# A change to a kernel

A Trainium2 kernel in Tile. Each change is traced through the code before it is run; then its result is given, and at the end why.

## The inputs

From the reference program:

~~~python
D_MODEL = 1024
BATCH = 1
SEQ = 1024
DEPTH = 1
ATT_HEADS = 8
HEAD_DIM = 64
D_ATT = ATT_HEADS * HEAD_DIM
Q_BLOCK = 128
ATT_SCALE = HEAD_DIM ** -0.5
FORGET_BIAS_MEAN = 2.0
D_CONV = 256
CONV_WIDTH = 31
POOL_WINDOWS = (2, 4, 8, 16)
N_POOL = len(POOL_WINDOWS)
POOL_GROUP = 64
D_POOL = N_POOL * POOL_GROUP
D_MIX = D_ATT + D_CONV + D_POOL
D_IN = 3 * D_ATT + ATT_HEADS + 2 * D_CONV + D_POOL
D_FF = 2816
FFN_CONV_WIDTH = 3
EPS = 1e-6
NEG = -1e30
DA_HEADS = 4
DA_QK = DA_HEADS * 2 * HEAD_DIM
DA_V = DA_HEADS * 2 * HEAD_DIM
NA_HEADS = 8
NA_W = NA_HEADS * HEAD_DIM
GRID_W = 64
NA_ROWS = 8
NA_COLS = 16
D_FF_2 = int(math.ceil(8 * D_MODEL / 3 / 256) * 256)
IN_COLS = 2 * DA_QK + DA_V + 3 * NA_W + 2 * D_MODEL
NEG_2 = -1e30
_drawn_inputs = setup_inputs
def setup_inputs(seed=0):
    out = dict(first_inputs(seed))
    for name, value in second_inputs(seed + 1).items():
        if name != "x":
            out[name + "_2"] = value
    return out
def setup_inputs(seed=0):
    import zlib
    import numpy as np
    out = dict(_drawn_inputs(seed))
    spreads = {}
    factors = {'norm1_g': 2.802,
     'q_norm_g': 8.0,
     'k_norm_g': 8.0,
     'conv_ln_g': 12.213,
     'conv_ln_b': 11.513,
     'norm2_g': 3.092,
     'lambda_q1_2': 8.0,
     'subln_w_2': 23.155,
     'rpb_2': 25.915,
     'post_mix_w_2': 19.899,
     'pre_ffn_w_2': 13.922,
     'post_ffn_w_2': 27.422,
     'conv_dw_b': 4.28}
    for name, (base, spread) in spreads.items():
        noise = np.random.default_rng([zlib.crc32(name.encode()), seed]).standard_normal(out[name].shape)
        drawn = base * np.exp(spread * noise) if base else spread * noise
        out[name] = __import__('jax').numpy.asarray(drawn.astype(out[name].dtype))
    for name, factor in factors.items():
        out[name] = (out[name] * factor).astype(out[name].dtype)
    return out
~~~

## The kernel

This version passes the check below. Parts that the changes do not touch are left out, as marked.

~~~python
from contextlib import ExitStack
import numpy as np
import concourse.bass as bass
import concourse.tile as tile
from concourse import mybir
from concourse.masks import make_identity
F32 = mybir.dt.float32
F32R = mybir.dt.float32r
AF = mybir.ActivationFunctionType
ALU = mybir.AluOpType
AX = mybir.AxisListType
PSUM = bass.MemoryType.PSUM
DRAM = bass.MemoryType.DRAM
P = 128
S = 1024
D = 1024
NB = S // P
# ... lines 18 to 31 left out
CAUSAL = [(0, i + 1) for i in range(NB)]
NEIGH = [(0, 4), (0, 4), (0, 5), (1, 5), (2, 5), (3, 5), (4, 4), (4, 4)]
def shape_constants():
# ... lines 35 to 41 left out
    ok = np.repeat(np.tile(col_in[:, None, :], (1, 2, 1))[:, None], 12, axis=1)
# ... lines 43 to 53 left out
            inv[g * 64:(g + 1) * 64, j, 16] = 1.0 / w
    return {
        "c_alibi": np.ascontiguousarray(alibi, dtype=np.float32),
# ... lines 57 to 62 stand in the diff
        self.probe = probe or (lambda name, ap: None)
        self.stop = stop
        e = ctx.enter_context
        self.cpool = e(tc.tile_pool(name="consts", bufs=1))
        self.small = e(tc.tile_pool(name="small", bufs=6))
        self.dram = e(tc.tile_pool(name="dram", bufs=1, space=DRAM))
# ... lines 69 to 74 stand in the diff
            kw["space"] = space
        return self.tc.tile_pool(**kw)
    def bufs_of(self, tag):
        b = {"fa": 2, "up": 3}.get(tag)
        return {} if b is None else {"bufs": b}
    def n(self, base):
        self.uid += 1
        return f"{base}_{self.uid}"
    def sm(self, w=1, tag="st", bufs=None):
        return self.small.tile([P, w], F32, tag=f"{tag}{w}", name=self.n(tag), bufs=bufs)
    def mm(self, out, lhsT, rhs, start, stop):
        self.nc.tensor.matmul(out, lhsT, rhs, start=start, stop=stop)
    def mm3(self, out, lh, ll, rh, rl, start, stop):
        self.mm(out, lh, rh, start, False)
        self.mm(out, lh, rl, False, False)
        self.mm(out, ll, rh, False, stop)
# ... lines 91 to 96 left out
        raw = self.wpool.tile([P, 1024], F32, tag="wr", name=self.n("wr"), bufs=2)
# ... lines 98 to 103 left out
    def load_cols(self, W, col, nk=8, k0=0, w=P, **kw):
        n = nk * w
        hi, lo = self.load_w([(lambda r: r[:, :n].rearrange("p (k m) -> p k m", k=nk),
                               W[k0 * P:(k0 + nk) * P, col:col + w].rearrange("(k p) m -> p k m", p=P))],
                             n=n, **kw)
        return (hi.rearrange("p (k m) -> p k m", k=nk), lo.rearrange("p (k m) -> p k m", k=nk))
    def rsqrt(self, ms, scale, w=1):
# ... lines 111 to 117 left out
        t = self.cpool.tile([P, D], F32, tag="gB", name=self.n("gB"), bufs=1)
        self.nc.sync.dma_start(out=t, in_=vec.partition_broadcast(P))
        return t
    def new_hT(self):
        hi = [self.hpool.tile([P, 8, 512], F32R, tag="hTh", name=self.n("hTh")) for _ in range(2)]
        lo = [self.hpool.tile([P, 8, 512], F32R, tag="hTl", name=self.n("hTl")) for _ in range(2)]
        return hi, lo
    def norm_T(self, i, src, gB, hT, pool, ps, xtag="xs", ttag="tr"):
        nc = self.nc
        xs = pool.tile([P, D], F32, tag=xtag, name=self.n("xs"), **self.bufs_of(xtag))
        ms = self.sm(1, "ms")
        nc.scalar.activation(out=xs, in_=src, func=AF.Square, accum_out=ms)
        r = self.rsqrt(ms, 1.0 / D)
        nc.vector.scalar_tensor_tensor(out=xs, in0=src, scalar=r, in1=gB, op0=ALU.mult, op1=ALU.mult)
        hf, b4 = divmod(i, 4)
        for c4 in range(2):
            tr = ps.tile([P, 512], F32, tag=ttag, name=self.n("tr"), **self.bufs_of(ttag))
            for c in range(4):
                nc.tensor.transpose(tr[:, c * P:(c + 1) * P], xs[:, (c4 * 4 + c) * P:(c4 * 4 + c + 1) * P], self.ident)
            dst = (slice(None), slice(c4 * 4, c4 * 4 + 4), slice(b4 * P, b4 * P + P))
            tv = tr.rearrange("p (c t) -> p c t", c=4)
            nc.scalar.copy(out=hT[0][hf][dst], in_=tv)
            nc.vector.tensor_tensor(out=hT[1][hf][dst], in0=tv, in1=hT[0][hf][dst].bitcast(F32), op=ALU.subtract)
    def lin_b(self, ps, w, hT, half, nk=8, k0=0, m=P):
        hi, lo = w
        for k in range(nk):
            self.mm3(ps, hi[:, k, :m], lo[:, k, :m], hT[0][half][:, k0 + k, :], hT[1][half][:, k0 + k, :],
                     k == 0, k == nk - 1)
    def lin_a(self, ps, ws, hT, blk):
# ... lines 147 to 149 left out
        for hi, lo in ws:
            for j in range(hi.shape[1]):
                xh, xl = hT[0][hf][:, k, sl], hT[1][hf][:, k, sl]
                self.mm(ps, xh, hi[:, j, :], k == 0, False)
                self.mm(ps, xh, lo[:, j, :], False, False)
                self.mm(ps, xl, hi[:, j, :], False, k == 7)
                k += 1
    def consts(self):
        nc, I, c = self.nc, self.I, self.cpool
        self.ident = c.tile([P, P], F32, tag="ident", name="ident")
# ... lines 160 to 165 stand in the diff
        self.vT = c.tile([P, nrow], F32, tag="vT", name="vT")
# ... lines 167 to 173 stand in the diff
                nc.sync.dma_start(out=st[o:o + r, :], in_=I[name].rearrange("o (r p) -> (o r) p", p=P))
                self.vcol[name] = o
                o += r
            for name in ("q_norm_g", "k_norm_g"):
                for j in range(2):
# ... lines 179 to 185 stand in the diff
            nc.sync.dma_start(out=cd, in_=I["conv_dw_w"][0])
            for j in range(2):
                nc.tensor.transpose(tp[:, 64 + j * 32:64 + j * 32 + 31], cd[:, j * P:(j + 1) * P], self.ident[:31, :31])
            nc.vector.tensor_copy(self.dwT, tp[:, 64:128].rearrange("p (j t) -> p j t", j=2)[:, :, :31])
            fd = sp.tile([2 * NF, 3, P], F32, tag="fd", name="fd")
            nc.sync.dma_start(out=fd, in_=I["ffn_dw_w"][0].rearrange("j (c p) -> c j p", p=P))
            for j in range(3):
                nc.tensor.transpose(tp[:, 128 + j * 64:128 + j * 64 + 2 * NF], fd[:, j, :], self.ident[:2 * NF, :2 * NF])
            nc.vector.tensor_copy(self.fdw, tp[:, 128:320].rearrange("p (j c) -> p j c", j=3)[:, :, :2 * NF])
        q = self.vcol["q_norm_g"]
        nc.vector.tensor_scalar(out=self.vT[:, q:q + 1], in0=self.vT[:, q:q + 1], scalar1=-0.125, scalar2=None, op0=ALU.mult)
        s = self.vcol["subln_w_2"]
        li = 1.0 - (0.8 - 0.6)
        nc.vector.tensor_scalar(out=self.vT[:, s:s + 1], in0=self.vT[:, s:s + 1], scalar1=li, scalar2=None, op0=ALU.mult)
    def vec(self, name, j=0):
        o = self.vcol[name] + j
# ... lines 202 to 209 stand in the diff
        else:
            nc.scalar.activation(out=nh, in_=ps_tile, func=AF.Identity, scale=scale)
            nc.vector.scalar_tensor_tensor(out=nl, in0=ps_tile, scalar=scale, in1=nh.bitcast(F32),
                                           op0=ALU.mult, op1=ALU.subtract)
        cs = slice(half * 512, half * 512 + 512)
        nc.sync.dma_start(out=dst[0, :, cs], in_=nh.bitcast(F32))
        nc.sync.dma_start(out=dst[1, :, cs], in_=nl.bitcast(F32))
    def load_stacks(self, pool, qd, kd, lane, bufs=2):
        nc = self.nc
        out = []
        for tag, src in (("QS", (qd[0], qd[1])), ("KH", (kd[0], kd[0])), ("KL", (kd[1], kd[1]))):
            t = pool.tile([P, S], F32R, tag=tag, name=self.n(tag), bufs=bufs)
            for j in range(2):
                nc.sync.dma_start(out=t[j * 64:(j + 1) * 64, :].bitcast(F32), in_=src[j][lane:lane + 64, :])
            out.append(t)
        return out
    def score_rows(self, st, qb, kb0, nb, in1, t, ps):
        nc = self.nc
        QS, KH, KL = st
# ... lines 229 to 235 stand in the diff
            self.mm(sc[:, :nn], q, KL[:, k0:k0 + nn], False, True)
            for a, b, ap in in1(b0 * P, b0 * P + nn):
                m2 = self.sm(1, "mx")
                nc.vector.tensor_tensor_reduce(out=t[:, a:b], in0=sc[:, a - b0 * P:b - b0 * P], in1=ap,
                                               op0=ALU.add, op1=ALU.min, scale=1.0, scalar=m, accum_out=m2)
                m = m2
        s = self.sm(1, "sum")
        nc.scalar.activation(out=t[:, :nb * P], in_=t[:, :nb * P], func=AF.Exp, scale=-1.0, bias=m, accum_out=s)
        return s
# ... lines 245 to 256 stand in the diff
                    nc.gpsimd.tensor_scalar(out=t[:, :nb * P], in0=t[:, :nb * P], scalar1=r, scalar2=1.0,
                                            op0=ALU.mult, op1=ALU.mult)
                    ts[qb] = t
                q0 = 2 * j
                kbs = sorted({k for qb in ts for k in range(spans[qb][0], sum(spans[qb]))})
                pieces = []
                for kb in kbs:
                    qs = [qb for qb in (q0, q0 + 1) if spans[qb][0] <= kb < sum(spans[qb])]
# ... lines 265 to 267 left out
                for pc in pieces:
                    if used + len(pc[1]) > 4:
                        banks.append(cur)
                        cur, used = [], 0
                    cur.append(pc)
                    used += len(pc[1])
                banks.append(cur)
                first = True
                for bk in banks:
                    tr = ps.tile([P, 512], F32, tag="tr", name=self.n("tr"))
                    o = 0
                    for kb, qs in bk:
                        for qb in qs:
                            c = (kb - spans[qb][0]) * P
                            nc.tensor.transpose(tr[:, o * P:(o + 1) * P], ts[qb][:, c:c + P], self.ident)
# ... lines 283 to 286 left out
                    nc.scalar.copy(out=ph[:, :w], in_=tr[:, :w])
                    nc.vector.tensor_tensor(out=pl[:, :w], in0=tr[:, :w], in1=ph[:, :w].bitcast(F32), op=ALU.subtract)
                    o = 0
                    for kb, qs in bk:
                        c0 = (j % 2) * 256 + (qs[0] - q0) * P
                        n = len(qs) * P
                        last = (kb, qs) == pieces[-1]
                        self.mm(pv[:, c0:c0 + n], V[:, kb, :], ph[:, o * P:o * P + n], first, False)
                        self.mm(pv[:, c0:c0 + n], V[:, kb, :], pl[:, o * P:o * P + n], False, last)
# ... lines 296 to 305 stand in the diff
        nh = 256 // hd
        for b2 in range(4):
            pt = ps.tile([P, 512], F32, tag="mm", name=self.n("mm"))
            for b in range(2):
                self.lin_a(pt[:, b * 256:(b + 1) * 256], ws, hT, b2 * 2 + b)
            vs = pool.tile([P, 2 * nh, 2, hd], F32R, tag="vst", name=self.n("vst"), bufs=1)
            pv = pt.rearrange("p (g e) -> p g e", e=hd)
            nc.scalar.copy(out=vs[:, :, 0, :], in_=pv)
            nc.vector.tensor_tensor(out=vs[:, :, 1, :], in0=pv, in1=vs[:, :, 0, :].bitcast(F32), op=ALU.subtract)
            for h in range(nh):
# ... lines 316 to 321 stand in the diff
        dr = self.dram
        hT = self.new_hT()
        self.mixD = dr.tile([8, P, S], F32, tag="mixD", name="mixD")
        qD = dr.tile([4, 2, P, S], F32, tag="qD", name="qD")
        kD = dr.tile([4, 2, P, S], F32, tag="kD", name="kD")
        vD = dr.tile([8, P, NB, P], F32, tag="vD", name="vD")
# ... lines 328 to 352 stand in the diff
                        V = pb.tile([P, NB, P], F32R, tag="V", name=self.n("V"))
                        nc.sync.dma_start(out=V.bitcast(F32), in_=vD[h])
                        cB = pb.tile([P, S], F32, tag="cB", name=self.n("cB"))
                        nc.sync.dma_start(out=cB, in_=cumD[h].partition_broadcast(P))
                        cG = pb.tile([P, NB, P], F32, tag="cG", name=self.n("cG"))
# ... lines 358 to 360 left out
                        def in1(qb, cB=cB, cG=cG):
                            def f(a, b):
                                d = qb * P
                                r = []
                                if a < min(b, d):
                                    r.append((a, min(b, d), cB[:, a:min(b, d)]))
                                if b > d:
# ... lines 368 to 375 stand in the diff
        nc.sync.dma_start(out=raw, in_=W[:, 1536:1544].rearrange("(k p) m -> p k m", p=P))
        hi = pc.tile([P, 8, 8], F32R, tag="fgh", name="fgh")
        lo = pc.tile([P, 8, 8], F32R, tag="fgl", name="fgl")
        self.split(raw, hi, lo)
        bf = pc.tile([8, 1], F32, tag="bf", name="bf")
        nc.sync.dma_start(out=bf, in_=self.I["b_f"].rearrange("o h -> h o"))
        z = pc.tile([8, S], F32, tag="fz", name="fz")
        for h in range(2):
# ... lines 384 to 389 stand in the diff
        nc.scalar.activation(out=e, in_=a, func=AF.Exp, scale=-1.0)
        u = pc.tile([8, S], F32, tag="fu", name="fu")
        nc.vector.tensor_scalar(out=u, in0=e, scalar1=1.0, scalar2=None, op0=ALU.add)
        nc.scalar.activation(out=a, in_=u, func=AF.Ln)
        nc.vector.scalar_tensor_tensor(out=e, in0=u, scalar=-1.0, in1=e, op0=ALU.add, op1=ALU.subtract)
        nc.scalar.activation(out=u, in_=a, func=AF.Exp, scale=-1.0)
        nc.vector.tensor_tensor(out=e, in0=e, in1=u, op=ALU.mult)
        nc.vector.tensor_tensor(out=a, in0=a, in1=e, op=ALU.subtract)
        nc.vector.scalar_tensor_tensor(out=z, in0=z, scalar=0.0, in1=a, op0=ALU.min, op1=ALU.subtract)
# ... lines 399 to 428 stand in the diff
            for b2 in range(2):
                tr = ps.tile([P, 512], F32, tag="tr", name=self.n("tr"))
                for b in range(2):
                    for j in range(2):
                        c = h * 512 + (b2 * 2 + b) * P
                        nc.tensor.transpose(tr[:, (b * 2 + j) * P:(b * 2 + j + 1) * P], acc[j][:, c:c + P], self.ident)
                for b in range(2):
                    sl = tr[:, b * 256:(b + 1) * 256]
# ... lines 437 to 441 left out
                    nc.vector.tensor_scalar(out=xn[:, b2 * 2 + b, :], in0=sl, scalar1=mv[:, 0:1], scalar2=r,
                                            op0=ALU.subtract, op1=ALU.mult)
            hs = []
            for j in range(2):
                tr = ps.tile([P, 512], F32, tag="tr", name=self.n("tr"))
                for b in range(4):
                    nc.tensor.transpose(tr[:, b * P:(b + 1) * P], xn[:, b, j * P:(j + 1) * P], self.ident)
                s = pc.tile([P, 512], F32, tag=f"hs{j}", name=self.n("hs"))
                nc.scalar.activation(out=s, in_=tr, func=AF.Silu, scale=self.vec("conv_ln_g", j), bias=self.vec("conv_ln_b", j))
                hs.append(s)
            for m in range(2):
                pt = ps.tile([P, 512], F32, tag="mm", name=self.n("mm"))
                for j in range(2):
                    self.mm(pt, pw[:, j, m * P:(m + 1) * P], hs[j], j == 0, j == 1)
# ... lines 456 to 461 stand in the diff
        nc.sync.dma_start(out=inv, in_=I["c_pool_inv"].rearrange("p (j t) -> p j t", j=2))
        wp = pc.tile([P, 2, P], F32, tag="wp", name="wp")
        nc.vector.memset(wp, 0.0)
        for j in range(2):
            for g in range(2):
                nc.sync.dma_start(out=wp[g * 64:(g + 1) * 64, j, g * 64:(g + 1) * 64], in_=I["pool_w"][0, 2 * j + g])
        Z = 16
        for j in range(2):
            w = self.load_cols(W, 2056 + j * P)
            u = pc.tile([P, Z + S], F32, tag="pu", name=self.n("pu"))
            nc.vector.memset(u[:, 0:Z], 0.0)
            for h in range(2):
# ... lines 474 to 479 stand in the diff
                nx = pc.tile([P, Z + S], F32, tag=("ps0", "ps1")[i % 2], name=self.n("psm"))
                nc.vector.memset(nx[:, 0:Z], 0.0)
                pr = sums[width]
                nc.gpsimd.tensor_tensor(out=nx[:, Z:], in0=pr[:, Z:], in1=pr[:, Z - width:Z + S - width], op=ALU.add)
                width *= 2
                sums[width] = nx
            dd = pc.tile([P, S], F32, tag="pd", name=self.n("pd"))
            for g in range(2):
                sl = slice(g * 64, (g + 1) * 64)
                sw = sums[WINDOWS[2 * j + g]]
                nc.vector.tensor_tensor(out=dd[sl, 0:16], in0=sw[sl, Z:Z + 16], in1=inv[sl, j, 0:16], op=ALU.mult)
                nc.vector.tensor_tensor(out=dd[sl, 0:16], in0=dd[sl, 0:16], in1=u[sl, Z:Z + 16], op=ALU.subtract)
                nc.vector.scalar_tensor_tensor(out=dd[sl, 16:], in0=sw[sl, Z + 16:], scalar=inv[sl, j, 16:17],
                                               in1=u[sl, Z + 16:], op0=ALU.mult, op1=ALU.subtract)
            for h in range(2):
                pt = ps.tile([P, 512], F32, tag="mm", name=self.n("mm"))
                self.mm(pt, wp[:, j, :], dd[:, h * 512:(h + 1) * 512], True, True)
                o = pc.tile([P, 512], F32, tag="mo", name=self.n("mo"), bufs=2)
                nc.scalar.activation(out=o, in_=pt, func=AF.Identity, scale=self.vec("pool_scale", j))
                nc.sync.dma_start(out=self.mixD[6 + j][:, h * 512:(h + 1) * 512], in_=o)
    def qk_unit(self, W, pr, hT, ps, pa, qD, kD):
        nc = self.nc
        ws = []
        for i in range(2):
            rows = W[i * 512:(i + 1) * 512]
            parts = []
            for j in range(2):
                c = j * 512 + pr * P
                parts.append((lambda r, j=j: r.rearrange("p (k m) -> p k m", k=4)[:, :, j * P:(j + 1) * P],
                              rows[:, c:c + P].rearrange("(k p) m -> p k m", p=P)))
            hi, lo = self.load_w(parts)
            ws.append((hi.rearrange("p (k m) -> p k m", k=4), lo.rearrange("p (k m) -> p k m", k=4)))
        for half in range(2):
            qn = []
            for b2 in range(2):
# ... lines 515 to 535 stand in the diff
        nc.sync.dma_start(out=raw, in_=src)
        for h in range(2):
            self.split(raw[:, h * 512:(h + 1) * 512], hT[0][h][:, c, :], hT[1][h][:, c, :], nc.vector)
    def out1(self, xpool):
        nc, I = self.nc, self.I
        W = I["w_out"][0]
        mT = self.new_hT()
        for c in (4, 5, 6, 7, 0, 1, 2, 3):
            self.split_T(self.mixD[c], mT, c)
        ps = self.ps_mix
        self.x1 = []
        for i in range(NB):
            t = xpool.tile([P, D], F32, tag="x1", name=self.n("x1"), bufs=NB)
            nc.sync.dma_start(out=t, in_=I["x"][0, i * P:(i + 1) * P, :])
            self.x1.append(t)
        gB = self.bcast_row(I["norm2_g"][0])
        hT = None
        order = (4, 5, 6, 7, 0, 1, 2, 3)
        with self.pool("p2", 2) as pp:
            for dh in range(2):
                ws = []
                for k in order:
                    ws.append(self.load_w([(lambda r: r[:, :512], W[k * P:(k + 1) * P, dh * 512:(dh + 1) * 512])],
                                          n=512, pool=pp, th="woh", tl="wol", bufs=12))
                for i in range(NB):
                    hf, b4 = divmod(i, 4)
                    pt = ps.tile([P, 512], F32, tag="mm", name=self.n("mm"))
                    for n, k in enumerate(order):
                        sl = slice(b4 * P, b4 * P + P)
                        xh, xl = mT[0][hf][:, k, sl], mT[1][hf][:, k, sl]
                        self.mm(pt, xh, ws[n][0], n == 0, False)
                        self.mm(pt, xh, ws[n][1], False, False)
                        self.mm(pt, xl, ws[n][0], False, n == 7)
                    xs = self.x1[i][:, dh * 512:(dh + 1) * 512]
                    nc.vector.tensor_tensor(out=xs, in0=pt, in1=xs, op=ALU.add)
# ... lines 571 to 630 left out
    def qk_b(self, W, qc, kc, hT, ps, pa, qdst, kdst):
        for col, dst, scale in ((qc, qdst, -0.125), (kc, kdst, None)):
            w = self.load_cols(W, col)
            for h in range(2):
                pt = ps.tile([P, 512], F32, tag="mm", name=self.n("mm"))
                self.lin_b(pt, w, hT, h)
                self.nat_store(pt, h, dst, pa, scale)
    def lam(self):
        nc, I, c = self.nc, self.I, self.cpool
        lt = c.tile([P, 4, 64], F32, tag="lt", name="lt")
        for j, name in enumerate(("lambda_q1_2", "lambda_k1_2", "lambda_q2_2", "lambda_k2_2")):
            nc.sync.dma_start(out=lt[:, j, :], in_=I[name][0].partition_broadcast(P))
        pr = c.tile([P, 2, 64], F32, tag="lp", name="lp")
        nc.vector.tensor_tensor(out=pr, in0=lt[:, 0:4:2, :], in1=lt[:, 1:4:2, :], op=ALU.mult)
        e = c.tile([P, 2], F32, tag="le", name="le")
        nc.vector.tensor_reduce(out=e, in_=pr, op=ALU.add, axis=AX.X)
# ... lines 647 to 649 left out
        nc.vector.tensor_scalar(out=self.neglam, in0=self.neglam, scalar1=-(0.8 - 0.6), scalar2=None, op0=ALU.add)
    def diff_head(self, h, qD, kD, vD, pool, ps, yD):
        nc = self.nc
        Nt = pool.tile([P, 1920], F32, tag="ali", name=self.n("ali"), bufs=1)
        nc.sync.dma_start(out=Nt, in_=self.I["c_alibi"][h])
        st = [self.load_stacks(pool, qD, kD, 64 * m, bufs=3) for m in range(2)]
        V = pool.tile([P, NB, 256], F32R, tag="V", name=self.n("V"), bufs=2)
        nc.sync.dma_start(out=V.bitcast(F32), in_=vD)
        for g in range(2):
            outs = []
            for qb in range(4 * g, 4 * g + 4):
# ... lines 661 to 664 left out
                for m in range(2):
                    tt = pool.tile([P, S], F32, tag="t", name=self.n("t"), bufs=4)
                    sm.append(self.score_rows(st[m], qb, 0, NB, in1, tt, ps))
                    t.append(tt)
                r0, r1, c1 = self.sm(1, "r0"), self.sm(1, "r1"), self.sm(1, "c1")
                nc.vector.reciprocal(out=r0, in_=sm[0])
# ... lines 671 to 677 stand in the diff
                        kb = b4 * 4 + b
                        nc.tensor.transpose(tr[:, b * P:(b + 1) * P], t[0][:, kb * P:(kb + 1) * P], self.ident)
                    ph = pool.tile([P, 512], F32R, tag="ph", name=self.n("ph"), bufs=2)
                    pl = pool.tile([P, 512], F32R, tag="pl", name=self.n("pl"), bufs=2)
                    nc.scalar.copy(out=ph, in_=tr)
                    nc.vector.tensor_tensor(out=pl, in0=tr, in1=ph.bitcast(F32), op=ALU.subtract)
                    for b in range(4):
                        kb = b4 * 4 + b
                        sl = slice(b * P, (b + 1) * P)
                        self.mm(pv[:, :256], ph[:, sl], V[:, kb, :], kb == 0, False)
                        self.mm(pv[:, :P], pl[:, sl], V[:, kb, 0:P], False, kb == NB - 1)
                o = pool.tile([P, P], F32, tag="o", name=self.n("o"), bufs=6)
                tmp = pool.tile([P, P], F32, tag="ot", name=self.n("ot"), bufs=2)
                nc.scalar.activation(out=tmp, in_=pv[:, P:256], func=AF.Identity, scale=r0)
                nc.vector.scalar_tensor_tensor(out=o, in0=pv[:, :P], scalar=r0, in1=tmp, op0=ALU.mult, op1=ALU.add)
                ms = self.sm(1, "oms")
                nc.scalar.activation(out=tmp, in_=o, func=AF.Square, accum_out=ms)
                r = self.rsqrt(ms, 1.0 / P)
                nc.vector.tensor_scalar(out=o, in0=o, scalar1=r, scalar2=None, op0=ALU.mult)
                outs.append(o)
            tr = ps.tile([P, 512], F32, tag="tr", name=self.n("tr"))
            for b in range(4):
                nc.tensor.transpose(tr[:, b * P:(b + 1) * P], outs[b], self.ident)
            ya = pool.tile([P, 512], F32, tag="ya", name=self.n("ya"), bufs=1)
            nc.scalar.activation(out=ya, in_=tr, func=AF.Identity, scale=self.vec("subln_w_2"))
            nc.sync.dma_start(out=yD[:, g * 512:(g + 1) * 512], in_=ya)
    def rpb_rows(self, pool):
# ... lines 705 to 708 left out
        nc.sync.dma_start(out=rp[:, 48:79], in_=self.I["rpb_2"][0].rearrange("h d c -> (h d) c"))
        nc.sync.dma_start(out=self.repD.rearrange("r (q c) -> r q c", q=64),
                          in_=rp.unsqueeze(1).to_broadcast([120, 64, 127]))
    def na_bias(self, h, pool, mask):
# ... lines 713 to 717 left out
            nc.sync.dma_start(out=F[qr * 64:(qr + 1) * 64, :].rearrange("p (d k) -> p d k", d=14), in_=src)
        N = pool.tile([P, 12 * P], F32, tag="N", name=self.n("N"), bufs=2)
        nc.gpsimd.tensor_tensor(out=N[:, :7 * P], in0=mask[:, :7 * P], in1=F, op=ALU.subtract)
# ... lines 721 to 726 stand in the diff
        qD = dr.tile([8, 2, P, S], F32, tag="q2D", name="q2D")
        kD = dr.tile([8, 2, P, S], F32, tag="k2D", name="k2D")
        vaD = dr.tile([4, P, NB, 256], F32, tag="vaD", name="vaD")
        vbD = dr.tile([8, P, NB, P], F32, tag="vbD", name="vbD")
        self.yD = dr.tile([8, P, S], F32, tag="yD", name="yD")
# ... lines 732 to 742 stand in the diff
            qka(0)
            with self.pool("p3d", 2) as pd:
                self.rpb_rows(pd)
                for h in range(4):
                    self.diff_head(h, qD[h], kD[h], vaD[h], pd, ps, self.yD[h])
# ... lines 748 to 752 left out
                        qkb(0)
                        vb(0)
            with self.pool("p3n", 2) as pn:
# ... lines 756 to 762 stand in the diff
                        V = pn.tile([P, NB, P], F32R, tag="V", name=self.n("V"))
                        nc.sync.dma_start(out=V.bitcast(F32), in_=vbD[h])
                        N = self.na_bias(h, pn, mask)
# ... lines 766 to 773 stand in the diff
                        vb(1)
                for c in range(16):
                    w = self.load_cols(W, 3072 + c * P)
# ... lines 777 to 783 stand in the diff
        nc, I, ps = self.nc, self.I, self.ps_mix
        Wa, Wb = I["w_branch_a_2"][0], I["w_branch_b_2"][0]
        mT = self.new_hT()
        with self.pool("p4", 2) as pp:
            yh = [pp.tile([P, 8, 512], F32R, tag="yh", name=self.n("yh")) for _ in range(2)]
            yl = [pp.tile([P, 8, 512], F32R, tag="yl", name=self.n("yl")) for _ in range(2)]
            for c in range(8):
                self.split_T(self.yD[c], (yh, yl), c)
            for m in range(8):
# ... lines 793 to 797 left out
                gs = []
                for j in range(2):
                    g = pp.tile([P, S], F32, tag=f"g{j}", name=self.n("g"))
                    nc.sync.dma_start(out=g, in_=self.gD[8 * j + m])
                    nc.scalar.activation(out=g, in_=g, func=AF.Sigmoid)
                    gs.append(g)
                for h in range(2):
                    hs = slice(h * 512, (h + 1) * 512)
                    for j in range(2):
                        pt = ps.tile([P, 512], F32, tag="mm", name=self.n("mm"))
                        ww = (w[0][:, 4 * j:4 * j + 4, :], w[1][:, 4 * j:4 * j + 4, :])
                        self.lin_b(pt, ww, (yh, yl), h, nk=4, k0=4 * j)
                        nc.vector.tensor_tensor(out=gs[j][:, hs], in0=pt, in1=gs[j][:, hs], op=ALU.mult)
                    nc.gpsimd.tensor_tensor(out=gs[0][:, hs], in0=gs[0][:, hs], in1=gs[1][:, hs], op=ALU.add)
                    self.split(gs[0][:, hs], mT[0][h][:, m, :], mT[1][h][:, m, :], nc.vector)
        return mT
    def out2(self, mT, xD, yD):
        nc, I, ps = self.nc, self.I, self.ps_mix
        W = I["w_out_2"][0]
        gp = self.bcast_row(I["post_mix_w_2"][0])
        hT = None
        with self.pool("p5", 2) as pp:
# ... lines 820 to 829 left out
                    pt = ps.tile([P, 512], F32, tag="mm", name=self.n("mm"))
# ... lines 831 to 843 left out
    def post_norm(self, o, g, xr, pool, tag):
        nc = self.nc
        jk = pool.tile([P, D], F32, tag=tag, name=self.n("jk"), **self.bufs_of(tag))
        ms = self.sm(1, "ms")
# ... lines 848 to 851 left out
def build(ctx, tc, I, out, probe=None, stop=None):
# ... lines 853 to 860 left out
        net.ps_mix = ps_ctx.enter_context(net.pool("ps_mix", 2, PSUM))
# ... lines 862 to 866 left out
        hT = net.out1(xp)
# ... lines 868 to 872 left out
        gB = net.bcast_row(I["pre_mix_w_2"][0])
# ... lines 874 to 884 left out
        net.ps_mix = ps
# ... lines 886 to 891 left out
        hT = net.out2(mT, x2D, x3D)
# ... lines 893 to 897 left out
        gB = net.bcast_row(I["post_ffn_w_2"][0])
# ... lines 899 to 922 left out
~~~

## The check

Each version is built for the chip and then run in the instruction-level simulator with its race detector on. The run must end, and the outputs must be finite and agree with the reference within bounds. A version can fail by a data race, a semaphore race, a deadlock, NaN or inf, wrong values, a read of memory that it has not written, or a refusal by the build. The simulator fills memory that was never written with NaN and refuses most reads of bytes that still belong to an earlier tile. Tile gives a tile its slot at its first write; tiles of one tag take their slots in the order in which the code first writes them, while other ready work may be reordered; a deadlock over slots is found when the kernel is built.

## Change 1, to the kernel above

~~~diff
--- before.py
+++ after.py
@@ -57,6 +57,9 @@
         "c_na_mask": np.ascontiguousarray(na_mask, dtype=np.float32),
         "c_pool_inv": np.ascontiguousarray(inv.reshape(P, 34), dtype=np.float32),
     }
+def drain(gen):
+    for _ in gen:
+        pass
 class Net:
     def __init__(self, ctx, tc, I, out, probe=None, stop=None):
         self.tc, self.nc, self.I, self.out = tc, tc.nc, I, out
@@ -69,6 +72,8 @@
         self.hpool = e(tc.tile_pool(name="hT", bufs=2))
         self.wpool = e(tc.tile_pool(name="w", bufs=3))
         self.uid = 0
+        self.hp = {}
+        self.nat = 3
     def pool(self, name, bufs=1, space=None):
         kw = dict(name=name, bufs=bufs, reuse_waits="tile")
         if space is not None:
@@ -160,6 +165,8 @@
         make_identity(nc, self.ident)
         self.mhalf = c.tile([P, 1], F32, tag="mhalf", name="mhalf")
         nc.vector.memset(self.mhalf, -0.5)
+    def vec_consts(self):
+        nc, I, c = self.nc, self.I, self.cpool
         rows = [("conv_dw_b", 2), ("conv_ln_g", 2), ("conv_ln_b", 2), ("pool_scale", 2),
                 ("b_gate_2", 16), ("subln_w_2", 1)]
         nrow = sum(r for _, r in rows) + 2
@@ -167,7 +174,7 @@
         self.vcol = {}
         self.dwT = c.tile([P, 2, 31], F32, tag="dwT", name="dwT")
         self.fdw = c.tile([P, 3, 2 * NF], F32, tag="fdw", name="fdw")
-        with self.pool("cst") as sp, self.pool("cst_ps", 1, PSUM) as pp:
+        with self.pool("cst") as sp:
             st = sp.tile([nrow, P], F32, tag="st", name="st")
             o = 0
             for name, r in rows:
@@ -179,7 +186,7 @@
                     nc.sync.dma_start(out=st[o:o + 1, j * 64:j * 64 + 64], in_=I[name])
                 self.vcol[name] = o
                 o += 1
-            tp = pp.tile([P, 512], F32, tag="tp", name="tp")
+            tp = self.ps_mix.tile([P, 512], F32, tag="tr", name="tp")
             nc.tensor.transpose(tp[:, :nrow], st, self.ident[:nrow, :nrow])
             nc.vector.tensor_copy(self.vT, tp[:, :nrow])
             cd = sp.tile([31, 256], F32, tag="cd", name="cd")
@@ -202,8 +209,8 @@
         return self.vT[:, o:o + 1]
     def nat_store(self, ps_tile, half, dst, pool, scale):
         nc = self.nc
-        nh = pool.tile([P, 512], F32R, tag="nh", name=self.n("nh"), bufs=2)
-        nl = pool.tile([P, 512], F32R, tag="nl", name=self.n("nl"), bufs=2)
+        nh = pool.tile([P, 512], F32R, tag="nh", name=self.n("nh"), bufs=self.nat)
+        nl = pool.tile([P, 512], F32R, tag="nl", name=self.n("nl"), bufs=self.nat)
         if scale is None:
             nc.scalar.copy(out=nh, in_=ps_tile)
             nc.vector.tensor_tensor(out=nl, in0=ps_tile, in1=nh.bitcast(F32), op=ALU.subtract)
@@ -229,7 +236,7 @@
         m = 3e38
         for b0 in range(0, nb, 4):
             nn = min(4, nb - b0) * P
-            sc = ps.tile([P, 512], F32, tag="sc", name=self.n("sc"))
+            sc = ps.tile([P, 512], F32, tag="sc", name=self.n("sc"), bufs=3)
             k0 = (kb0 + b0) * P
             q = QS[:, qb * P:(qb + 1) * P]
             self.mm(sc[:, :nn], q, KH[:, k0:k0 + nn], True, False)
@@ -245,12 +252,14 @@
     def attn_head(self, st, V, lane, spans, in1, pool, ps, dst):
         nc = self.nc
         for g in range(2):
-            pv = ps.tile([P, 512], F32, tag="pv", name=self.n("pv"))
+            pv = ps.tile([P, 512], F32, tag="pv", name=self.n("pv"), bufs=1)
             for j in (2 * g, 2 * g + 1):
                 ts = {}
                 for qb in (2 * j, 2 * j + 1):
                     kb0, nb = spans[qb]
-                    t = pool.tile([P, max(n for _, n in spans) * P], F32, tag="t", name=self.n("t"), bufs=3)
+                    w = max(spans[2 * j][1], spans[2 * j + 1][1])
+                    t = pool.tile([P, w * P], F32, tag=f"t{w}", name=self.n("t"),
+                                  bufs=2 * len({jj for jj in range(4) if max(spans[2 * jj][1], spans[2 * jj + 1][1]) == w}))
                     s = self.score_rows(st, qb, kb0, nb, in1(qb), t, ps)
                     r = self.sm(1, "rs")
                     nc.vector.reciprocal(out=r, in_=s)
@@ -296,10 +305,11 @@
                         first = False
                         o += len(qs)
             other = 64 - lane
-            tmp = pool.tile([P, 512], F32, tag="pvt", name=self.n("pvt"), bufs=1)
+            tmp = pool.tile([P, 512], F32, tag="pvt", name=self.n("pvt"), bufs=2)
             nc.scalar.copy(out=tmp[lane:lane + 64, :], in_=pv[other:other + 64, :])
-            nc.vector.tensor_tensor(out=dst[lane:lane + 64, g * 512:(g + 1) * 512], in0=pv[lane:lane + 64, :],
+            nc.vector.tensor_tensor(out=tmp[lane:lane + 64, :], in0=pv[lane:lane + 64, :],
                                     in1=tmp[lane:lane + 64, :], op=ALU.add)
+            nc.sync.dma_start(out=dst[lane:lane + 64, g * 512:(g + 1) * 512], in_=tmp[lane:lane + 64, :])
     def v_unit(self, W, col, hT, ps, pool, dst, hd):
         nc = self.nc
         ws = [self.load_cols(W, col, nk=4, k0=4 * i, w=256) for i in range(2)]
@@ -316,6 +326,7 @@
                 nc.sync.dma_start(
                     out=dst[h][:, b2 * 2:b2 * 2 + 2, :],
                     in_=vs.rearrange("p (b h) t e -> p b h (t e)", b=2)[:, :, h, :].bitcast(F32))
+            yield
     def mix1(self):
         nc, I, tc = self.nc, self.I, self.tc
         W = I["w_in"][0]
@@ -328,25 +339,38 @@
         cumD = dr.tile([8, S], F32, tag="cumD", name="cumD")
         ps = self.ps_mix
         gB = self.bcast_row(I["norm1_g"][0])
+        def vu(g):
+            return self.v_unit(W, 1024 + 256 * g, hT, ps, pa, [vD[4 * g + h] for h in range(4)], 64)
+        def qku(pr):
+            return self.qk_unit(W, pr, hT, ps, pa, qD, kD)
         with self.pool("p1a") as pa:
             with self.pool("xin", 3) as px:
+                units = [vu(0)]
                 for i in range(NB):
                     xt = px.tile([P, D], F32, tag="xt", name=self.n("xt"))
                     nc.sync.dma_start(out=xt, in_=I["x"][0, i * P:(i + 1) * P, :])
                     self.norm_T(i, xt, gB, hT, px, ps)
+                    if i == 3:
+                        self.vec_consts()
+                    if i % 2 == 1:
+                        for u in units:
+                            next(u, None)
+                for u in units:
+                    drain(u)
             with self.pool("conv", 1) as pc:
-                self.fgate(W, hT, pc, ps, cumD)
-                self.conv_branch(W, hT, pc, ps)
-                self.pool_branch(W, hT, pc, ps)
+                bg = self.conv_tail(pc, ps)
+                drain(self.conv_in(W, hT, pc, ps, 0))
+                qk0 = qku(0)
+                for u in (self.conv_in(W, hT, pc, ps, 1), self.fgate(W, hT, pc, ps, cumD),
+                          qk0, self.pool_branch(W, hT, pc, ps), vu(1), qku(1)):
+                    for _ in u:
+                        for _ in range(4):
+                            next(bg, None)
+                drain(bg)
             with self.pool("p1b", 2) as pb:
-                self.v_unit(W, 1024, hT, ps, pa, [vD[h] for h in range(4)], 64)
-                self.qk_unit(W, 0, hT, ps, pa, qD, kD)
                 for pr in range(4):
-                    if pr + 1 < 4:
-                        self.qk_unit(W, pr + 1, hT, ps, pa, qD, kD)
-                    if pr == 0:
-                        self.v_unit(W, 1280, hT, ps, pa, [vD[4 + h] for h in range(4)], 64)
-                    dst = pb.tile([P, S], F32, tag="attc", name=self.n("attc"))
+                    if 1 <= pr < 3:
+                        drain(qku(pr + 1))
                     for hh in range(2):
                         h = 2 * pr + hh
                         st = self.load_stacks(pb, qD[pr], kD[pr], hh * 64)
@@ -368,8 +392,7 @@
                                     r.append((d, d + P, cG[:, qb, :]))
                                 return r
                             return f
-                        self.attn_head(st, V, hh * 64, CAUSAL, in1, pb, ps, dst)
-                    nc.sync.dma_start(out=self.mixD[pr], in_=dst)
+                        self.attn_head(st, V, hh * 64, CAUSAL, in1, pb, ps, self.mixD[pr])
     def fgate(self, W, hT, pc, ps, cumD):
         nc = self.nc
         raw = pc.tile([P, 8, 8], F32, tag="fgr", name="fgr")
@@ -384,6 +407,8 @@
             pt = ps.tile([P, 512], F32, tag="mm", name=self.n("mm"))
             self.lin_b(pt[0:8, :], (hi, lo), hT, h, m=8)
             nc.scalar.activation(out=z[:, h * 512:(h + 1) * 512], in_=pt[0:8, :], func=AF.Identity, bias=bf)
+            if h == 0:
+                yield
         a = pc.tile([8, S], F32, tag="fa", name="fa")
         nc.vector.scalar_tensor_tensor(out=a, in0=z, scalar=-1.0, in1=z, op0=ALU.mult, op1=ALU.max)
         e = pc.tile([8, S], F32, tag="fe", name="fe")
@@ -399,30 +424,38 @@
         nc.vector.memset(u, 1.0)
         nc.vector.tensor_tensor_scan(out=e, data0=u, data1=z, initial=0.0, op0=ALU.mult, op1=ALU.add)
         nc.sync.dma_start(out=cumD, in_=e)
-    def conv_branch(self, W, hT, pc, ps):
+        yield
+    def conv_in(self, W, hT, pc, ps, j):
+        nc = self.nc
+        wb = self.load_cols(W, 1544 + 256 + j * P)
+        wa = self.load_cols(W, 1544 + j * P)
+        hp = pc.tile([P, 30 + S], F32, tag=f"hp{j}", name=self.n("hp"))
+        self.hp[j] = hp
+        nc.gpsimd.memset(hp[:, 0:30], 0.0)
+        for h in range(2):
+            pt = ps.tile([P, 512], F32, tag="mm", name=self.n("mm"))
+            self.lin_b(pt, wb, hT, h)
+            sg = pc.tile([P, 512], F32, tag="sg", name=self.n("sg"), bufs=2)
+            nc.scalar.activation(out=sg, in_=pt, func=AF.Sigmoid)
+            yield
+            pt = ps.tile([P, 512], F32, tag="mm", name=self.n("mm"))
+            self.lin_b(pt, wa, hT, h)
+            nc.vector.tensor_tensor(out=hp[:, 30 + h * 512:30 + (h + 1) * 512], in0=pt, in1=sg, op=ALU.mult)
+            yield
+    def conv_tail(self, pc, ps):
         nc, I = self.nc, self.I
         pw = pc.tile([P, 2, 256], F32, tag="pw", name="pw")
         nc.sync.dma_start(out=pw, in_=I["conv_pw_w"][0].rearrange("(k p) m -> p k m", p=P))
         acc = []
         for j in range(2):
-            wb = self.load_cols(W, 1544 + 256 + j * P)
-            wa = self.load_cols(W, 1544 + j * P)
-            hp = pc.tile([P, 30 + S], F32, tag=f"hp{j}", name=self.n("hp"))
-            nc.vector.memset(hp[:, 0:30], 0.0)
-            for h in range(2):
-                pt = ps.tile([P, 512], F32, tag="mm", name=self.n("mm"))
-                self.lin_b(pt, wb, hT, h)
-                sg = pc.tile([P, 512], F32, tag="sg", name=self.n("sg"), bufs=2)
-                nc.scalar.activation(out=sg, in_=pt, func=AF.Sigmoid)
-                pt = ps.tile([P, 512], F32, tag="mm", name=self.n("mm"))
-                self.lin_b(pt, wa, hT, h)
-                nc.vector.tensor_tensor(out=hp[:, 30 + h * 512:30 + (h + 1) * 512], in0=pt, in1=sg, op=ALU.mult)
+            hp = self.hp[j]
             ac = pc.tile([P, S], F32, tag=f"ac{j}", name=self.n("ac"))
             nc.vector.tensor_scalar(out=ac, in0=hp[:, 0:S], scalar1=self.dwT[:, j, 0:1], scalar2=self.vec("conv_dw_b", j),
                                     op0=ALU.mult, op1=ALU.add)
             for t in range(1, 31):
                 nc.vector.scalar_tensor_tensor(out=ac, in0=hp[:, t:t + S], scalar=self.dwT[:, j, t:t + 1], in1=ac,
                                                op0=ALU.mult, op1=ALU.add)
+                yield
             acc.append(ac)
         for h in range(2):
             xn = pc.tile([P, 4, 256], F32, tag="xn", name=self.n("xn"), bufs=1)
@@ -456,6 +489,7 @@
                 o = pc.tile([P, 512], F32, tag="mo", name=self.n("mo"), bufs=2)
                 nc.scalar.copy(out=o, in_=pt)
                 nc.sync.dma_start(out=self.mixD[4 + m][:, h * 512:(h + 1) * 512], in_=o)
+            yield
     def pool_branch(self, W, hT, pc, ps):
         nc, I = self.nc, self.I
         inv = pc.tile([P, 2, 17], F32, tag="pinv", name="pinv")
@@ -474,6 +508,7 @@
                 pt = ps.tile([P, 512], F32, tag="mm", name=self.n("mm"))
                 self.lin_b(pt, w, hT, h)
                 nc.scalar.copy(out=u[:, Z + h * 512:Z + (h + 1) * 512], in_=pt)
+                yield
             sums = {1: u}
             width = 1
             for i in range(2 * j + 2):
@@ -515,21 +550,23 @@
                 pt = ps.tile([P, 512], F32, tag="mm", name=self.n("mm"))
                 for b in range(2):
                     self.lin_a(pt[:, b * 256:(b + 1) * 256], ws, hT, half * 4 + b2 * 2 + b)
-                sq = pa.tile([P, 512], F32, tag="sq", name=self.n("sq"), bufs=1)
-                nc.scalar.activation(out=sq, in_=pt, func=AF.Square)
+                q = pa.tile([P, 512], F32, tag="qn", name=self.n("qn"), bufs=3)
+                nc.scalar.activation(out=q, in_=pt, func=AF.Square)
                 ms = self.sm(8, "qms")
-                nc.vector.tensor_reduce(out=ms, in_=sq.rearrange("p (g e) -> p g e", e=64), op=ALU.add, axis=AX.X)
+                nc.vector.tensor_reduce(out=ms, in_=q.rearrange("p (g e) -> p g e", e=64), op=ALU.add, axis=AX.X)
                 r = self.rsqrt(ms, 1.0 / 64, 8)
-                q = pa.tile([P, 512], F32, tag="qn", name=self.n("qn"), bufs=3)
                 nc.vector.tensor_tensor(out=q.rearrange("p (g e) -> p g e", e=64), in0=pt.rearrange("p (g e) -> p g e", e=64),
                                         in1=r.unsqueeze(2).to_broadcast([P, 8, 64]), op=ALU.mult)
                 qn.append(q)
+                if b2 == 0:
+                    yield
             for j, (dst, g) in enumerate(((qD, "q_norm_g"), (kD, "k_norm_g"))):
                 tr = ps.tile([P, 512], F32, tag="tr", name=self.n("tr"))
                 for b in range(4):
                     nc.tensor.transpose(tr[:, b * P:(b + 1) * P],
                                         qn[b // 2][:, (b % 2) * 256 + j * P:(b % 2) * 256 + (j + 1) * P], self.ident)
                 self.nat_store(tr, half, dst[pr], pa, self.vec(g))
+            yield
     def split_T(self, src, hT, c):
         nc = self.nc
         raw = self.wpool.tile([P, 1024], F32, tag="wr", name=self.n("wr"), bufs=2)
@@ -671,7 +708,7 @@
                 nc.vector.reciprocal(out=r1, in_=sm[1])
                 nc.vector.tensor_scalar(out=c1, in0=sm[0], scalar1=r1, scalar2=self.neglam, op0=ALU.mult, op1=ALU.mult)
                 nc.vector.scalar_tensor_tensor(out=t[0], in0=t[1], scalar=c1, in1=t[0], op0=ALU.mult, op1=ALU.add)
-                pv = ps.tile([P, 512], F32, tag="pv", name=self.n("pv"))
+                pv = ps.tile([P, 512], F32, tag="pv", name=self.n("pv"), bufs=1)
                 for b4 in range(2):
                     tr = ps.tile([P, 512], F32, tag="tr", name=self.n("tr"))
                     for b in range(4):
@@ -721,6 +758,7 @@
         nc.gpsimd.tensor_tensor(out=N[:, 7 * P:], in0=mask[:, 7 * P:], in1=F[:, P:6 * P], op=ALU.subtract)
         return N
     def mix2(self, hT):
+        self.nat = 2
         nc, I = self.nc, self.I
         W = I["w_in_2"][0]
         dr, ps = self.dram, self.ps_mix
@@ -732,11 +770,11 @@
         self.gD = dr.tile([16, P, S], F32, tag="gD", name="gD")
         with self.pool("p3a") as pa:
             def va(g):
-                self.v_unit(W, 1024 + 256 * g, hT, ps, pa, [vaD[2 * g + h] for h in range(2)], P)
+                drain(self.v_unit(W, 1024 + 256 * g, hT, ps, pa, [vaD[2 * g + h] for h in range(2)], P))
             def qka(h):
                 self.qk_b(W, P * h, 512 + P * h, hT, ps, pa, qD[h], kD[h])
             def vb(g):
-                self.v_unit(W, 2560 + 256 * g, hT, ps, pa, [vbD[4 * g + h] for h in range(4)], 64)
+                drain(self.v_unit(W, 2560 + 256 * g, hT, ps, pa, [vbD[4 * g + h] for h in range(4)], 64))
             def qkb(p):
                 self.qk_b(W, 1536 + P * p, 2048 + P * p, hT, ps, pa, qD[4 + p], kD[4 + p])
             va(0)
@@ -756,7 +794,6 @@
                 mask = pn.tile([P, 12 * P], F32, tag="mask", name="mask", bufs=1)
                 nc.sync.dma_start(out=mask, in_=I["c_na_mask"])
                 for pr in range(4):
-                    dst = pn.tile([P, S], F32, tag="attc", name=self.n("attc"))
                     for hh in range(2):
                         h = 2 * pr + hh
                         st = self.load_stacks(pn, qD[4 + pr], kD[4 + pr], hh * 64)
@@ -766,8 +803,7 @@
                         def in1(qb, N=N):
                             off = (7 if 2 <= qb <= 5 else NEIGH[qb][0] - qb + 3) * P
                             return lambda a, b: [(a, b, N[:, off + a:off + b])]
-                        self.attn_head(st, V, hh * 64, NEIGH, in1, pn, ps, dst)
-                    nc.sync.dma_start(out=self.yD[4 + pr], in_=dst)
+                        self.attn_head(st, V, hh * 64, NEIGH, in1, pn, ps, self.yD[4 + pr])
                     if pr < 3:
                         qkb(pr + 1)
                     if pr == 0:
@@ -777,7 +813,7 @@
                     for h in range(2):
                         pt = ps.tile([P, 512], F32, tag="mm", name=self.n("mm"))
                         self.lin_b(pt, w, hT, h)
-                        g = pa.tile([P, 512], F32, tag="nh", name=self.n("gs"), bufs=2)
+                        g = pa.tile([P, 512], F32, tag="nh", name=self.n("gs"), bufs=self.nat)
                         nc.scalar.activation(out=g, in_=pt, func=AF.Identity, bias=self.vec("b_gate_2", c))
                         nc.sync.dma_start(out=self.gD[c][:, h * 512:(h + 1) * 512], in_=g)
     def merge2(self):
~~~

### Trace

1. Hunks in order.
- `drain`, `self.hp`, `self.nat = 3` are added.
- `consts` is split. `vec_consts` fills `vT`, `dwT`, `fdw`, and its `tp` moves to `ps_mix` tag "tr".
- `nat_store`: "nh"/"nl" get bufs `self.nat`.
- `score_rows`: "sc" gets bufs 3.
- `attn_head`: "pv" gets bufs 1, "t" becomes tags `t{w}`, "pvt" gets bufs 2, and the sum is made in `tmp` and stored to DRAM.
- `v_unit`, `fgate`, `pool_branch`, `qk_unit` become generators.
- `mix1`: `vu(0)` is interleaved with the norm loop, `vec_consts` is called at i == 3, and the conv tail `bg` is advanced 4 steps per unit yield. "attc" is removed.
- `conv_branch` is split into `conv_in(j)` and `conv_tail`, joined through `self.hp[j]`. The pad memset moves to GpSimd.
- `qk_unit`: "sq" is removed, "qn" is reused for the squares.
- `diff_head`: "pv" gets bufs 1.
- `mix2`: `self.nat = 2`, `v_unit` is drained, "attc" is removed, and the gate tile uses `self.nat`.

2. PSUM banks of `ps_mix` (bufs 2). Before: mm 2 + tr 2 + sc 2 + pv 2 = 8. After: mm 2 + tr 2 + sc 3 + pv 1 = 8. The Trainium skill, PSUM page, gives 8 banks per partition, so the total fits exactly. "sc" is allocated in `score_rows` only, and both printed "pv" allocations say `bufs=1`. The pool `cst_ps` is gone, so no ninth bank is asked for while `ps_mix` is open.

3. One "pv" slot. In `attn_head`, `pv` of g=0 is last read by the copy and the add, both written before g=1 allocates `pv`. In `diff_head`, `pv` is read by the activation and the `scalar_tensor_tensor` before the next qb. The release precedes the next first write in both, so no cycle forms.

4. `vu(0)` in the norm loop. Trip b2 reads blocks `b2 * 2 + b`. `next` runs at i = 1, 3, 5, 7, giving b2 = 0 (blocks 0, 1), b2 = 1 (2, 3), b2 = 2 (4, 5), b2 = 3 (6, 7). Each follows `norm_T` of those blocks. `lin_a` reads only the slice of `blk`; the lines forming `hf` and `sl` are left out. The two weight tiles of `ws` stay live over the loop, and no other weight load is written there, so 2 of 3 `wpool` slots suffice. The final `drain` only ends the generator.

5. `vec_consts` at i == 3. The first users of `vT`/`dwT` are `conv_tail`, `qk_unit` and `pool_branch`, all after the loop. `self.vcol` is set by then. `tp` takes a "tr" slot, its readers are all inside `vec_consts`, and the next `norm_T` allocates afterwards. `self.ident` still comes from `consts`. `ps_mix` exists because `mix1` already uses it.

6. Does `bg` read `hp[1]` before it is written? `conv_in(0)` is drained first, so `hp[0]` is complete at the first `next(bg)`. Yields of `bg`: 30 for j=0 (t = 1..30), 30 for j=1, 2 for h. Step 31 executes `hp = self.hp[1]`. Unit yields: `conv_in(1)` 4, `fgate` 2, `qk0` 4, `pool_branch` 4, `vu(1)` 4, `qku(1)` 4. After `conv_in(1)` the count is 16 steps, and `hp[1]` is fully written: pad 0:30, then 30:542 and 542:1054. After `fgate` it is 24. Step 31 falls after the second yield of `qk0` (steps 29 to 32), well past the last write of `hp[1]`. Steps 61 and 62 fall after yield 16 (steps 61 to 64), the second of `vu(1)`. `acc` is complete at step 60.

7. Tiles live across yields, against what `bg` allocates. During steps 1 to 60 `bg` allocates only `pw`, `ac0`, `ac1`, each its own tag. The h trips allocate "tr", "mm", "xn", "hs", "mo" and finish their reads before `yield`. At the second yield of `vu(1)`, its `pt` has been read and `vs` stored; only `ws` is held, and `pw` is loaded straight into `pc`, not through `wpool`. "mo" has bufs 2 in both `conv_tail` and `pool_branch`, and no "mo" tile spans a yield. `sg` spans a yield under a tag `bg` never uses.

8. Weight slots between units. The units run one after another in code, each holding at most two weight tiles (`wb`, `wa`; `ws`). `qk0 = qku(0)` executes nothing until iterated. Two live tiles against 3 slots leave room.

9. `qk_unit`. `q` receives the squares, the reduce reads them, then `tensor_tensor(out=q..., in0=pt..., in1=r...)` overwrites all 512 columns. Values equal the earlier form. Two "qn" tiles are live per half, against bufs 3. One PSUM input only. Coverage: pr 0 and 1 in the conv block; `1 <= pr < 3` gives `qku(2)` and `qku(3)`, each written one trip before `load_stacks` reads it. `vD[0..3]` comes from `vu(0)`, `vD[4..7]` from `vu(1)`, and `cumD` from `fgate`, whose DMA stands before its last yield.

10. Tags `t{w}`. CAUSAL: j = 0..3 gives w = 2, 4, 6, 8, each with bufs 2, for two tiles live per j. NEIGH: w = 4, 5, 5, 4, so both tags have bufs 4, consistent within a tag. Each tile is at least `nb * P` wide, which bounds `t[:, :nb * P]`.

11. SBUF per partition. `p1b`: "t" goes from 12 KiB to 2×(1+2+3+4) = 20 KiB, "pvt" adds 2, "attc" frees 8: net +2 KiB. `p1a`: "nh"/"nl" add 4, "sq" frees 2: net +2 KiB. `p3n`: 7.5 KiB becomes 8+10 = 18 KiB, +2, −8: net +4.5 KiB. The `conv` pool keeps its tags, and `p1a` (now vst 4, qn 6, nh/nl 12 KiB) is open around it as before. `cst` now opens inside `xin`. The `wpool` tile sizes and other allocations are left out, so no total can be formed.

12. Tail of `attn_head`. The copy fills `tmp[lane:lane + 64]`, the add reads and writes the same range in place with one PSUM input and one SBUF input, and the DMA reads only those 64 partitions. No unwritten half is read. The source is SBUF, as required since the Trainium skill, DMA page, denies DMA any PSUM route. Lanes 0 and 64 with g = 0, 1 cover all of `mixD[pr]` and `yD[4 + pr]` in four disjoint stores. The removed whole-tile store carried the dependency to `split_T`; the four stores now write the same DRAM pool tile, tracked as `qD` stores are.

13. GpSimd memset of `hp[:, 0:30]` targets SBUF in F32, which is legal. Its reader is VectorE, a cross-engine dependency on a pool tile. The columns are disjoint from the VectorE writes at 30 onwards.

14. `self.nat`. In `p1a` all "nh"/"nl" use 3. `mix2` sets 2 before any allocation in `p3a`, so `nat_store` and the gate tile agree. Every printed call of a new generator is drained or iterated; `qk_b` is still a plain function. `va(g)` calls in left-out lines go through the drained wrappers.

15. No fault follows from the printed lines. The riskiest new access is `hp = self.hp[1]` in `conv_tail`, closed by the count in step 6: `conv_in(W, hT, pc, ps, 1)` is first in the unit tuple and ends at step 16, while the read comes at step 31. The remaining risk is SBUF space, which step 11 cannot total, with a refusal by the build as the outcome. The forecast is a pass.

Verdict before the run: it passes the check (chance of passing: 70 in 100).

### Result

The version passed the check.

## Why change 1 passed

A near version deadlocked:

~~~text
DeadlockException: Deadlock detected!
Tile gB_1126_4942 (needed by I-4943, InstDMACopy from kernel.py::124) is waiting for a slot of tag 'gB' of pool 'consts' (bufs=1); all of that tag's slots are held by gB_5_103.
Tile wh_32_237 (needed by I-239, InstTensorCopy from kernel.py::98) is waiting for a slot of tag 'wh' of pool 'w' (bufs=3); all of that tag's slots are held by wh_21_161, wh_24_167, wh_29_230.
Tile wr_117_873 (needed by I-874, InstDMACopy from kernel.py::104) is waiting for a slot of tag 'wr' of pool 'w' (bufs=2); all of that tag's slots are held by wr_114_867, wr_31_234.
[cut]
~~~

From that version to this one:

~~~diff
--- before.py
+++ after.py
@@ -346,5 +346,5 @@
         with self.pool("p1a") as pa:
             with self.pool("xin", 3) as px:
-                units = [vu(0), qku(0)]
+                units = [vu(0)]
                 for i in range(NB):
                     xt = px.tile([P, D], F32, tag="xt", name=self.n("xt"))
@@ -361,6 +361,7 @@
                 bg = self.conv_tail(pc, ps)
                 drain(self.conv_in(W, hT, pc, ps, 0))
+                qk0 = qku(0)
                 for u in (self.conv_in(W, hT, pc, ps, 1), self.fgate(W, hT, pc, ps, cumD),
-                          self.pool_branch(W, hT, pc, ps), vu(1), qku(1)):
+                          qk0, self.pool_branch(W, hT, pc, ps), vu(1), qku(1)):
                     for _ in u:
                         for _ in range(4):
~~~

The risk lay in weight tiles held across a `yield`. The message gives the limit: tag 'wh' of pool 'w' has bufs=3. The code gives the demand: `v_unit` and `qk_unit` each build a `ws` of two weight loads and read it on every trip. The check's rule is that a tile takes its slot at its first write, in code order within a tag.

The near version had `units = [vu(0), qku(0)]`. At i = 1 both generators start, asking 2 + 2 = 4 'wh' tiles of 3 slots. The message shows `wh_32_237` waiting while `wh_21_161`, `wh_24_167` and `wh_29_230` hold the tag, likely the two of `vu(0)` and the first of `qku(0)`. The third is released only after the last trip of `qku(0)`, which comes after matmuls that need the fourth. The first two are released after trip b2 = 3 of `vu(0)`, whose "mm" tile comes later in tag order (bufs 2) than the first two `pt` tiles of `qku(0)`, which cannot complete and so hold both slots. The waits on 'wr' and 'gB' likely follow from this. Tile found the cycle while building, so no program resulted.

The passing version keeps `units = [vu(0)]`, two tiles live, and iterates `qk0` to its end between `fgate` and `pool_branch`. The interleaved `conv_tail` shows no weight load through `wpool` in its printed lines. The pass is a simulator result; the chip was not run.

The trace in hindsight. The forecast was right. Steps 4 and 8 decided it: two weight tiles live against 3 slots, no other load in the norm loop. Both rested on left-out lines of `load_w`; the message confirms 'wh' has bufs=3. Step 15 ranked `self.hp[1]` as riskiest, while the near version broke on weight slots. The sums of step 11 recount as written, `p3n` as 18 − 7.5 + 2 − 8 = 4.5 KiB. Step 7 assumed left-out `conv_tail` lines. The build settles the SBUF doubt of step 11.

To carry over. When generators are interleaved, add up per tag the tiles each holds across a `yield` and compare the sum with that tag's bufs; tiles that are read again on a later trip must all fit at once where, as with "mm" here, the waiting generator can come to hold every slot of a tag that those trips still need.
